# A change to a kernel

A Trainium2 kernel in raw Bass. Each change is traced through the code before it is run; then its result is given, and at the end why.

## The inputs

From the reference program:

~~~python
D_MODEL = 1024
BATCH = 1
SEQ = 1024
DEPTH = 1
DEC_BATCH = 8
DEC_SEQ = 4
PAST_LEN = 4096
PAGE_SIZE = 128
MLA_HEADS = 16
QK_NOPE = 64
QK_ROPE = 32
V_HEAD = 64
Q_LORA = 384
KV_LORA = 256
ROPE_THETA = 10000.0
Q_BLOCK = 128
ATTN_SCALE = (QK_NOPE + QK_ROPE) ** -0.5
SSM_EXPAND = 2
D_INNER = SSM_EXPAND * D_MODEL
SSM_HEADDIM = 64
SSM_HEADS = D_INNER // SSM_HEADDIM
SSM_GROUPS = 4
SSM_STATE = 128
CONV_WIDTH = 4
CONV_DIM = D_INNER + 2 * SSM_GROUPS * SSM_STATE
SSD_CHUNK = 256
D_FF = ((8 * D_MODEL // 3 + 255) // 256) * 256
ALPHA = (2.0 * DEPTH) ** 0.25
BETA = (8.0 * DEPTH) ** -0.25
IN_SPLITS = (Q_LORA, KV_LORA, QK_ROPE, D_INNER, CONV_DIM, SSM_HEADS, 2 * D_MODEL)
IN_OFFSETS = tuple(sum(IN_SPLITS[:i + 1]) for i in range(len(IN_SPLITS) - 1))
D_IN_PROJ = sum(IN_SPLITS)
kernel_name = "hybrid_mla_ssd_gated_deepnorm_step"
~~~

The reference program's inputs, by name, type and shape:

~~~text
x_prompt: float32 [1, 1024, 1024]
x_sample: float32 [8, 4, 1024]
cache_ckv: float32 [1, 320, 128, 256]
cache_kpe: float32 [1, 320, 128, 32]
state_ssm: float32 [1, 8, 32, 64, 128]
state_conv: float32 [1, 8, 3, 3072]
page_table: int32 [8, 32]
w_in: float32 [1, 1024, 7872]
b_gate: float32 [1, 2048]
q_norm_g: float32 [1, 384]
kv_norm_g: float32 [1, 256]
w_uq: float32 [1, 384, 1536]
w_ukv: float32 [1, 256, 2048]
conv_w: float32 [1, 4, 3072]
conv_b: float32 [1, 3072]
dt_bias: float32 [1, 32]
a_log: float32 [1, 32]
d_skip: float32 [1, 32]
ssm_norm_g: float32 [1, 2048]
w_branch_a: float32 [1, 1024, 1024]
w_branch_b: float32 [1, 2048, 1024]
w_out: float32 [1, 1024, 1024]
ln1_g: float32 [1, 1024]
ln1_b: float32 [1, 1024]
w_ffn_gate: float32 [1, 1024, 2816]
w_ffn_up: float32 [1, 1024, 2816]
w_ffn_down: float32 [1, 2816, 1024]
ln2_g: float32 [1, 1024]
ln2_b: float32 [1, 1024]
~~~

## The kernel

This version passes the check below. Parts that the changes do not touch are left out, as marked.

~~~python
from contextlib import ExitStack, contextmanager
import math
import numpy as np
import concourse.bass as bass
from concourse import mybir
F32 = mybir.dt.float32
F32R = mybir.dt.float32r
BF16 = mybir.dt.bfloat16
I32 = mybir.dt.int32
ALU = mybir.AluOpType
ACT = mybir.ActivationFunctionType
AX = mybir.AxisListType.X
P = 128
D_MODEL, SEQ, NB, NT = 1024, 1024, 8, 4
NS = NB * NT
TOK = SEQ + NS
CH = TOK // 3
HEADS, NOPE, ROPE, VH = 16, 64, 32, 64
QH = NOPE + ROPE
QL, KL = 384, 256
PAGE, PAST = 128, 4096
NPG = PAST // PAGE
DI, SH, SP_, SG, SN = 2048, 32, 64, 4, 128
# ... lines 24 to 26 left out
SCALE = QH ** -0.5
KT = D_MODEL // P
C_Q, C_KV, C_PE = 0, QL, QL + KL
# ... lines 30 to 33 left out
UNIT = 1024
RAW, SPLIT = 4, 2
class Tally:
    def __init__(self, sem):
        self.sem, self.n, self.loops = sem, 0, []
# ... lines 39 to 43 left out
    def adds(self, by):
        self.n += by
        return by
    def next(self, by=1):
        self.n += by
        return self.value()
    def same(self):
        return self.value()
    def held(self, by=1):
        self.n += by
        return self.value(by)
# ... lines 55 to 71 left out
TS = 88
LEAD = 6
# ... lines 74 to 86 stand in the diff
    s = np.arange(NS)
    same = (s[:, None] // NT == s[None, :] // NT)
    c["causal_s"] = np.zeros((P, NS))
# ... lines 90 to 105 left out
    parts = [c[n].reshape(P, -1).astype(np.float32) for n in names]
    where, at = {}, 0
# ... lines 108 to 115 left out
def build(nc, a, o, stop=99, debug=None):
    sems = {}
    taken = {"yt_full0": ("x_full0", 48), "yt_full1": ("x_full1", 32), "gt_full0": ("st_full", 48),
             "gt_full1": ("rope_full", 32), "tok_stored": ("x_stored", 32),
             "tok_turned": ("x_turned", 9), "g_hi": ("x_hi", 9), "g_split": ("x_split", 9),
             "affine_ready": ("keys_turned", 9), "scaled": ("keys_out", 9), "centred": ("crow_turned", 6),
# ... lines 122 to 129 stand in the diff
             "weights_turned": ("da_ready", 1), "keys_turned4": ("conv_done0", 12),
# ... lines 131 to 137 stand in the diff
        if name not in sems:
            sems[name] = nc.alloc_semaphore(name)
        return sems[name]
# ... lines 141 to 152 left out
        if debug is not None and name in debug:
# ... lines 154 to 167 left out
    raw = fixed("raw", [P, RAW, UNIT])
    whi = [fixed(f"whi{s}", [P, UNIT], F32R) for s in range(SPLIT)]
    wlo = [fixed(f"wlo{s}", [P, UNIT], F32R) for s in range(SPLIT)]
    table, where, _ = constants()
    cst = fixed("cst", [P, table.shape[1]])
    vecs = fixed("vecs", [P, 96])
    dskip = fixed("dskip", [P, DI // P])
    epsc = fixed("epsc", [P, 4])
    xhi = fixed("xhi", [P, KT, TOK], F32R)
    xlo = fixed("xlo", [P, KT, TOK], F32R)
    floor = fixed.at
    def const(name):
        at, n = where[name]
        return cst[:, at:at + n]
    ident, ones = const("ident"), const("ones")
    V_GATE, V_QN, V_KVN, V_SSM, V_L1G, V_L1B, V_L2G, V_L2B, V_END = 0, 16, 19, 21, 37, 45, 53, 61, 69
    ps = nc.alloc_psum_tensor("ps", [P, 8, 512], F32)
    def out3(b, n=P):
        return ps[0:n, 3 * b:3 * b + 3, 0:CH]
    def thirds(ap):
        return ap.rearrange("p (c n) -> p c n", c=3)
# ... lines 189 to 191 left out
    d_q = scratch("d_q", [HEADS, QH, TOK])
    d_k = scratch("d_k", [HEADS, NOPE, SEQ])
    d_v = scratch("d_v", [HEADS, P, SEQ // P * VH])
    d_kr = scratch("d_kr", [ROPE, TOK])
    d_kvs = scratch("d_kvs", [KL, NS])
# ... lines 197 to 201 left out
    w_in = a["w_in"][0]
# ... lines 203 to 205 left out
    ar = Arena(floor)
# ... lines 207 to 210 left out
    ar = Arena(floor)
    small = ar("small", [P, TOK])
    cq = ar("cq", [P, 3, TOK])
    ckv = ar("ckv", [P, 2, TOK])
    qn_hi, qn_lo = ar("qn_hi", [P, 3, TOK], F32R), ar("qn_lo", [P, 3, TOK], F32R)
    kn_hi, kn_lo = ar("kn_hi", [P, 2, TOK], F32R), ar("kn_lo", [P, 2, TOK], F32R)
    rope_t = ar("rope_t", [P, 2, TOK])
    sq = ar("sq", [P, 2, TOK])
    rs = ar("rs", [P, 2, TOK])
# ... lines 220 to 229 stand in the diff
    HG = SH // SG
    at_conv = floor + 6 * 64 * (-(-TOK * 4 // 64))
    NCONV = CONV // P
    ar = Arena(floor)
# ... lines 234 to 241 left out
    ar = Arena(at_conv)
# ... lines 243 to 263 left out
    ar = Arena(at_z)
# ... lines 265 to 271 left out
    ar = Arena(at_st)
# ... lines 273 to 275 left out
    ar = Arena(at_cw)
# ... lines 277 to 279 left out
    ar = Arena(at_cv)
# ... lines 281 to 283 left out
    ar = Arena(at_so)
    s_new = [ar(f"s_new{b}", [P, 4, P]) for b in range(NEWS)]
    assert ar.at <= at_ccol
    ar = Arena(at_ccol)
    s_xe[1] = ar("s_xe1", [P, HG, SP_])
    assert ar.at <= at_crow
    ar = Arena(at_crow)
# ... lines 291 to 294 left out
    ar = Arena(at_xo)
# ... lines 296 to 298 left out
    ar = Arena(low)
# ... lines 300 to 320 left out
    NBK = NPG // 2
    prb, prt = ar("prb", [P, NBK + 1, P]), ar("prt", [P, NBK + 1, P])
    oseq = ar("oseq", [P, NB, KL])
    ar = Arena(at_kvt)
# ... lines 325 to 327 left out
    ar = Arena(at_kvt)
# ... lines 329 to 331 left out
    ar = Arena(low)
# ... lines 333 to 341 left out
    ar = Arena(at_g)
# ... lines 343 to 347 left out
    ar = Arena(low)
# ... lines 349 to 357 left out
    part, gnorm = ar("part", [P, TOK]), [rsrow, ar("gnorm1", [P, TOK])]
    ar = Arena(low)
# ... lines 360 to 377 left out
    def _(sp):
        k = Counts()
        for name, by in credit.items():
            sp.sem_inc(sem(name), by)
        first = where["ones"][0] + where["ones"][1]
        sp.dma_start(cst[:, 0:first], a["table"][:, 0:first]).then_inc(sem("ident_full"), 16)
        unit = [0]
        def weights(pieces):
            s = unit[0] % RAW
            if unit[0] >= RAW:
                sp.wait_ge(sem("unit_split"), k["unit_split"].next())
            for view, src in pieces:
                sp.dma_start(view(raw[:, s]), src).then_inc(sem(f"raw_full{s}"), k[f"raw_full{s}"].adds(16))
            unit[0] += 1
        def columns(n):
            return lambda r: r.rearrange("p (k n) -> p k n", n=n)
        def tile_of(w, col, n=P):
            return w[:, bass.ds(col, n)].rearrange("(k p) n -> p k n", p=P)
# ... lines 396 to 400 left out
        for name, at, n in (("b_gate", V_GATE, 16), ("q_norm_g", V_QN, 3), ("kv_norm_g", V_KVN, 2),
                            ("ssm_norm_g", V_SSM, 16), ("ln1_g", V_L1G, 8), ("ln1_b", V_L1B, 8),
                            ("ln2_g", V_L2G, 8), ("ln2_b", V_L2B, 8)):
# ... lines 404 to 408 left out
        def small_unit():
            def part(j):
                return lambda r: r.rearrange("p (k n) -> p k n", n=P)[:, :, 32 * j:32 * j + 32]
# ... lines 412 to 424 stand in the diff
                weights([(lambda r: r[:, 0:3 * 2 * QH].rearrange("p (k n) -> p k n", k=3),
                          tile_of(w_uq, (i * 4 + j) * 2 * QH, 2 * QH))])
# ... lines 427 to 431 left out
        sp.wait_ge(sem("unit_done"), 14)
# ... lines 433 to 443 left out
        sp.wait_ge(sem("stored"), 48)
# ... lines 445 to 503 left out
                        sp.wait_ge(sem("stored"), 80)
# ... lines 505 to 513 left out
        sp.wait_ge(sem("unit_done"), 74)
# ... lines 515 to 602 left out
        for i in range(9):
            n = P if i < 8 else NS
            sp.wait_ge(sem("left_read"), k["left_read"].next())
            sp.wait_ge(sem("right_read"), k["right_read"].next())
            dst = o["y_prompt"][0, i * P:i * P + n, :] if i < 8 else o["y_sample"].rearrange("b t d -> (b t) d")
            sp.dma_start(dst, ytok[i][0:n, :]).then_inc(sem("tok_stored"), k["tok_stored"].adds(16))
        sp.wait_ge(sem("tok_stored"), k["tok_stored"].same())
    @block.gpsimd
    def _(pool):
        k = Counts()
        pool.memset(epsc[:, 0:1], 1e-6)
# ... lines 614 to 629 stand in the diff
                with looped(pool, turns, {k["unit_split"]: 4, k["unit_hi"]: 4, k["unit_done"]: 4} |
                            {k[f"raw_full{s}"]: 16 for s in range(RAW)}):
                    for u in range(first, first + RAW):
                        split(u % RAW, u % SPLIT)
            for u in range(end - rest, end):
                split(u % RAW, u % SPLIT)
# ... lines 636 to 650 stand in the diff
            pool.wait_ge(sem("unit_done"), k["unit_done"].next())
            src = raw[:, u % RAW].rearrange("p (k h c n) -> p k h c n", k=2, h=4, n=NOPE)
            hi, lo = (t[s][:, :].rearrange("p (k c h n) -> p k h c n", k=2, h=4, n=NOPE) for t in (whi, wlo))
            for j in range(2):
                last = pool.tensor_tensor(hi[:, j], src[:, j], ones[:, 0:1].unsqueeze(2).unsqueeze(3).broadcast_to([P, 4, 2, NOPE]), ALU.mult)
            last.then_inc(sem("unit_hi"), k["unit_hi"].adds(1))
            pool.wait_ge(sem("unit_hi"), k["unit_hi"].same())
# ... lines 658 to 665 stand in the diff
            split_keys_and_values(u, u % SPLIT)
        split_units(18, UNITS[2] + NCONV + 2)
# ... lines 668 to 729 left out
    def _(pe):
# ... lines 731 to 742 left out
        pe.transpose(ps[:, 6, 0:V_END], rows[:, :], ident[0:V_END, 0:V_END])
        pe.wait_ge(sem("drow_wide"), 1)
# ... lines 745 to 754 stand in the diff
                for c, (at, width) in enumerate(chunks):
                    last = pe.matmul(ps[0:m, 3 * b + c, 0:width], w(j), x[:, j, at:at + width],
# ... lines 757 to 796 stand in the diff
                pe.transpose(ps[0:n, 6 + i % 2, j * P:(j + 1) * P], ckv[:, j, i * P:i * P + n], ident[:, :])
            last = pe.transpose(ps[0:n, 6 + i % 2, KL:KL + ROPE], small[R0:R1, i * P:i * P + n], ident[R0:R1, R0:R1])
            last.then_inc(sem("keys_turned"), k["keys_turned"].adds(1))
        def keys_and_values(s):
# ... lines 801 to 807 stand in the diff
                for t in range(4 * half, 4 * half + 4):
                    if t % 2 == 0 and s:
                        pe.wait_ge(sem("v_read"), k["v_read"].next())
                    for i in range(6):
                        j, part = divmod(i, 3)
                        x, w = ((kn_hi, hi), (kn_lo, hi), (kn_hi, lo))[part]
                        last = pe.matmul(ps[:, VBANK[t // 2], t % 2 * 256:t % 2 * 256 + 256], x[:, j, t * P:(t + 1) * P], w[:, j * 512 + 256:(j + 1) * 512],
                                         start=i == 0, stop=i == 5)
# ... lines 816 to 828 stand in the diff
        pe.wait_ge(sem("keys_out"), k["keys_out"].next(2))
# ... lines 830 to 858 left out
        last = pe.matmul(ps[0:NS, 6, 256:288], const("same_s")[0:NS], da[0:NS, 8], start=True, stop=True)
# ... lines 860 to 867 left out
        last = pe.matmul(ps[0:SH, 7, 0:NS], da[0:NS, 8, :], const("causal_s")[0:NS], start=True, stop=True)
# ... lines 869 to 881 left out
        def third():
# ... lines 883 to 889 left out
                pe.wait_ge(sem("out_free0"), k["out_free0"].next())
            for i in range(3 * KT):
                j, part = divmod(i, 3)
# ... lines 893 to 895 left out
            done = "unit_done" if c == 2 else "third_done"
# ... lines 897 to 902 left out
                pe.wait_ge(sem("bt_read"), k["bt_read"].next())
                pe.wait_ge(sem("cb_read"), k["cb_read"].next())
            else:
                pe.wait_ge(sem("out_free1"), k["out_free1"].next())
# ... lines 907 to 909 left out
            pe.matmul(ps[0:n, BC, P:P + n], s_b[l][:, 0:n], s_c[l][:, 0:n], start=True, stop=True).then_inc(sem("pre_ready"), k["pre_ready"].adds(1))
# ... lines 911 to 917 left out
            pe.matmul(ps[:, PR, :], s_bt[b][:, :], s_xe[b][:, :].rearrange("p h q -> p (h q)"), start=True, stop=True).then_inc(sem("prod_ready"), k["prod_ready"].adds(1))
# ... lines 919 to 1003 left out
        pe.wait_ge(sem("bf_ready"), k["bf_ready"].next(2))
# ... lines 1005 to 1059 left out
        pe.wait_ge(sem("bt_read"), k["bt_read"].next())
        pe.wait_ge(sem("cb_read"), k["cb_read"].next())
# ... lines 1062 to 1087 left out
                last.then_inc(sem("uk_turned"), k["uk_turned"].adds(1))
        pe.wait_ge(sem("uk_ready"), k["uk_ready"].next(8))
# ... lines 1090 to 1092 left out
        last.then_inc(sem("lat_ready"), k["lat_ready"].adds(1))
        def turn_keys(b, i, first=False):
# ... lines 1095 to 1190 left out
        out_free[0] = "res_free"
        def group_sums():
            pe.wait_ge(sem("row_read"), k["row_read"].same())
            pe.wait_ge(sem("squares_added"), k["squares_added"].next())
# ... lines 1195 to 1210 left out
        def group_half(s, b, half, ready=None):
# ... lines 1212 to 1241 left out
        def unit_third(u, c, ready=None):
# ... lines 1243 to 1252 left out
            last.then_inc(sem("unit_done" if c == 2 else "third_ok"), k["unit_done" if c == 2 else "third_ok"].adds(1))
# ... lines 1254 to 1259 left out
            pe.wait_ge(sem("squares_added"), k["squares_added"].next())
# ... lines 1261 to 1292 left out
        def gate_and_up(ready=None):
            for u in range(4):
                dense(u, u % 2, ahi, alo, KT, ready=ready if u == 0 else None)
        def down(v):
            pe.wait_ge(sem("f_split"), k["f_split"].next(2))
            for s in range(2):
                pe.wait_ge(sem("unit_split"), k["unit_split"].next())
                for e in range(4):
                    pe.wait_ge(sem(f"res_free{e % 2}"), k[f"res_free{e % 2}"].next())
                    view = lambda t: lambda j: t[:, j * 512 + e * P:j * 512 + (e + 1) * P]
# ... lines 1303 to 1312 left out
        def last_down(c, e0, e1):
            for e in range(e0, e1):
# ... lines 1315 to 1317 left out
                    pe.wait_ge(sem("part_read"), k["part_read"].next())
                for i in range(6):
                    j, part = divmod(i, 3)
# ... lines 1321 to 1323 left out
                last.then_inc(sem("part_done"), k["part_done"].adds(1))
        thirds_scaled = [0]
        def by_token(i):
            n = P if i < 8 else NS
            if i == 0:
                pe.wait_ge(sem("part_read"), k["part_read"].next(6))
            if i >= 3:
                pe.wait_ge(sem("left_read"), k["left_read"].next())
                pe.wait_ge(sem("right_read"), k["right_read"].next())
            while thirds_scaled[0] * CH < i * P + n:
                pe.wait_ge(sem("affine_ready"), k["affine_ready"].next(KT))
# ... lines 1335 to 1358 left out
    def _(act):
        k = Counts()
        def x_hi(b, at, n):
            act.wait_ge(sem("x_turned"), k["x_turned"].next())
            src = ps[:, 2 * b:2 * b + 2, :].rearrange("p a n -> p (a n)")[:, 0:KT * n].rearrange("p (j n) -> p j n", n=n)
            act.activation(xhi[:, :, bass.ds(at, n)], src, ACT.Copy).then_inc(sem("x_hi"), k["x_hi"].adds(1))
        for t in range(8):
            x_hi(t % 2, t * P, P)
        x_hi(0, SEQ, NS)
# ... lines 1368 to 1394 stand in the diff
            act.wait_ge(sem("keys_out"), k["keys_out"].next())
# ... lines 1396 to 1420 stand in the diff
        act.wait_ge(sem("keys_turned"), k["keys_turned"].next(9))
        for s in range(4):
            for half, b in enumerate((0, 1)):
# ... lines 1424 to 1426 left out
                act.activation(kvh[b], src, ACT.Copy).then_inc(sem(f"out_free{b}"), k[f"out_free{b}"].adds(1))
                act.wait_ge(sem(f"out_free{b}"), k[f"out_free{b}"].same())
# ... lines 1429 to 1439 left out
        def conv_out(n):
            b, tile = n % 2, (n + DI // P) % NCONV
            act.wait_ge(sem("unit_done"), k["unit_done"].next())
            act.activation(thirds(xraw[b][:, CW - 1:]), out3(b), ACT.Copy).then_inc(sem(f"out_free{b}"), k[f"out_free{b}"].adds(1))
# ... lines 1444 to 1448 left out
        def x_out(half):
            act.wait_ge(sem("x_whole"), k["x_whole"].next(4))
            act.dma_start(d_x[half * 4 * P:(half + 1) * 4 * P].rearrange("(j p) n -> p j n", p=P), xo[:, :, :]).then_inc(sem("x_stored"), k["x_stored"].adds(16))
# ... lines 1452 to 1481 left out
        def third_out():
            u, c = divmod(thirds_done[0], 3)
            thirds_done[0] += 1
            done = "unit_done" if c == 2 else "third_done"
# ... lines 1486 to 1488 left out
            func, bias = (ACT.Silu, 0.0) if u < 16 else (ACT.Sigmoid, vecs[:, V_GATE + u - 16:V_GATE + u - 15])
            act.activation(zo[u % 2][:, c * CH:(c + 1) * CH], ps[:, c, 0:CH], func, bias=bias).then_inc(sem(f"third_free{c}"), k[f"third_free{c}"].adds(1))
            if c == 2:
                for i in range(3):
                    act.wait_ge(sem(f"third_free{i}"), k[f"third_free{i}"].same())
                dst = d_z[u * P:(u + 1) * P, :] if u < 16 else d_g[(u - 16) * P:(u - 15) * P, :]
# ... lines 1495 to 1500 left out
            act.wait_ge(sem("pre_ready"), k["pre_ready"].next())
            act.activation(s_bt[b][0:n, :], ps[0:n, 4, 0:P], ACT.Copy).then_inc(sem("bt_read"), k["bt_read"].adds(1))
# ... lines 1503 to 1546 left out
        act.wait_ge(sem("stored"), k["stored"].same())
# ... lines 1548 to 1607 left out
            act.wait_ge(sem("uk_turned"), k["uk_turned"].next())
            act.activation(ukt[:, 2 * i:2 * i + 2, :].rearrange("p h c -> p (h c)"), ps[0:NOPE, i, :], ACT.Copy).then_inc(sem("uk_ready"), k["uk_ready"].adds(1))
        act.wait_ge(sem("lat_ready"), k["lat_ready"].next())
        for j in range(2):
            act.activation(qall[:, :, j, :].rearrange("p b (h t) -> p b h t", t=NT),
                                               ps[:, j, :].rearrange("p (h b t) -> p b h t", h=HEADS, t=NT), ACT.Copy).then_inc(sem("qlat_ready"), k["qlat_ready"].adds(1))
# ... lines 1614 to 1645 left out
            act.dma_start(d_att[:, SEQ:TOK].rearrange("(j p) n -> p j n", p=P), oats[:, :, :]).then_inc(sem("stored"), k["stored"].adds(16))
            act.wait_ge(sem("stored"), k["stored"].same())
# ... lines 1648 to 1667 left out
        done = UNITS[6]
# ... lines 1669 to 1671 left out
            act.wait_ge(sem("unit_done"), done + 12 + 4 * g)
# ... lines 1673 to 1679 left out
                act.wait_ge(sem("unit_done"), done + 20 + e)
# ... lines 1681 to 1693 left out
        def root_of(c):
            act.wait_ge(sem("sums_done"), k["sums_done"].next())
            n = CH // TS
            act.activation(stat[0:TS, c * n:(c + 1) * n], ps[0:TS, 7, CH:CH + n], ACT.Sqrt, bias=epsc[0:TS, 1:2],
                           scale=1.0 / D_MODEL).then_inc(sem("rooted"), k["rooted"].adds(1))
# ... lines 1699 to 1721 left out
            act.wait_ge(sem("unit_done"), k["unit_done"].next())
            act.activation(thirds(fg[j]), out3(0), ACT.Silu).then_inc(sem("res_free0"), k["res_free0"].adds(1))
            act.wait_ge(sem("unit_done"), k["unit_done"].next())
# ... lines 1725 to 1743 left out
            act.activation(ytok[i][0:n, 0:512], ps[0:n, 2 * (i % 3), :], ACT.Copy).then_inc(sem("left_read"), k["left_read"].adds(1))
# ... lines 1745 to 1765 left out
    def _(dve):
        k = Counts()
        def x_lo(b, at, n):
            dve.wait_ge(sem("x_hi"), k["x_hi"].next())
            src = ps[:, 2 * b:2 * b + 2, :].rearrange("p a n -> p (a n)")[:, 0:KT * n].rearrange("p (j n) -> p j n", n=n)
            dve.tensor_tensor(xlo[:, :, bass.ds(at, n)], src,
                                               xhi[:, :, bass.ds(at, n)].bitcast(F32), ALU.subtract).then_inc(sem("x_split"), k["x_split"].adds(1))
# ... lines 1773 to 1776 left out
        dve.tensor_copy(drow2[:, :].rearrange("p (a b) -> p a b", a=2),
                        drow[:, :].unsqueeze(2).broadcast_to([16, 2, 64])).then_inc(sem("drow_wide"), 1)
        dve.wait_ge(sem("vecs_turned"), 1)
# ... lines 1780 to 1792 stand in the diff
                dve.tensor_tensor(lo[:, j], t[:, j], hi[:, j].bitcast(F32), ALU.subtract).then_inc(sem(f"{name}_split"), k[f"{name}_split"].adds(1))
        def square(to, src):
            dve.tensor_tensor(sq[:, to], src, src, ALU.mult).then_inc(step.sem, step.adds(1))
            dve.wait_ge(step.sem, step.same())
        def add_squares(to, last):
            name = "sq_ready" if last else "dve_step"
# ... lines 1799 to 1842 stand in the diff
            dve.wait_ge(sem(f"keys_stored{i % 2}"), k[f"keys_stored{i % 2}"].held(32))
# ... lines 1844 to 1855 stand in the diff
            k[f"out_free{b}"].n = SET_USES
        for s in range(4):
            for name in (("q_stored0", "q_stored1") if s == 0 else ("keys_stored0", "keys_stored1") if s == 1 else (f"v_stored{s % 2}",)):
                dve.wait_ge(sem(name), k[name].same() if s < 2 else 32)
            for v, bank in enumerate(VBANK):
                if v < 3:
                    dve.wait_ge(sem("v_turned"), k["v_turned"].next())
                else:
                    dve.wait_ge(sem("unit_done"), 14 + s + 1)
# ... lines 1865 to 1872 left out
            dve.memset(xraw[b][:, 0:CW - 1], 0.0).then_inc(sem("dve_step"), k["dve_step"].adds(1))
        dve.wait_ge(sem("cw_ready"), k["cw_ready"].same())
        dve.wait_ge(sem("dve_step"), k["dve_step"].same())
        def conv_tile(n):
# ... lines 1877 to 1879 left out
            dve.wait_ge(sem(f"out_free{b}"), k[f"out_free{b}"].next())
            dve.wait_ge(sem(f"cv_free{b}"), k[f"cv_free{b}"].held())
            dve.tensor_copy(xs7[b][:, :, 0:3], cw[:, t, 5:29].rearrange("p (s t) -> p s t", t=3)).then_inc(step.sem, step.adds(1))
            dve.tensor_copy(xs7[b][:, :, 3:7], xraw[b][:, 3 + SEQ:].rearrange("p (s t) -> p s t", t=NT)).then_inc(step.sem, step.adds(1))
            dve.tensor_copy(ccol[:, t, 0:3], xraw[b][:, SEQ:SEQ + 3]).then_inc(step.sem, step.adds(1))
            dve.tensor_scalar(cv[b][:, 0:SEQ], xraw[b][:, 0:SEQ], tap(0), tap(4), ALU.mult, ALU.add).then_inc(sem("conv_a"), k["conv_a"].adds(1))
            dve.wait_ge(step.sem, step.same())
            dve.tensor_copy(ccol[:, t, 3:27].rearrange("p (s t) -> p s t", t=3), xs7[b][:, :, 4:7]).then_inc(step.sem, step.adds(1))
            dve.tensor_scalar(sample, xs7[b][:, :, 0:NT], tap(0), tap(4), ALU.mult, ALU.add).then_inc(sem("conv_a"), k["conv_a"].adds(1))
# ... lines 1889 to 1964 left out
            dve.wait_ge(sem("pre_ready"), k["pre_ready"].next())
            xt = ps[0:n, 3, :].rearrange("p (h q) -> p h q", q=SP_)
            dve.tensor_tensor(s_xd[b][0:n], xt, wide(dt_, SP_), ALU.mult).then_inc(sem("xd_ready"), k["xd_ready"].adds(1))
            dve.wait_ge(sem("bt_read"), k["bt_read"].next())
# ... lines 1969 to 1976 left out
            dve.wait_ge(sem("cb_read"), k["cb_read"].same())
# ... lines 1978 to 1992 left out
            dve.wait_ge(sem("prod_ready"), k["prod_ready"].next())
# ... lines 1994 to 2005 left out
                dve.wait_ge(sem("stored"), 80)
# ... lines 2007 to 2047 left out
        dve.wait_ge(sem("unit_done"), 74)
        dve.tensor_copy(ident_b[:, :], ident).then_inc(sem("bf_ready"), k["bf_ready"].adds(1))
        dve.tensor_copy(after_b[:, :], const("after")).then_inc(sem("bf_ready"), k["bf_ready"].adds(1))
# ... lines 2051 to 2118 left out
        dve.wait_ge(sem("qlat_ready"), k["qlat_ready"].next(2))
# ... lines 2120 to 2188 left out
            dve.tensor_tensor(sq4[0], sq4[0], sq4[2], ALU.add).then_inc(sem("squares_added"), k["squares_added"].adds(1))
# ... lines 2190 to 2318 left out
        def add_squares(n):
            for h in (4, 2, 1):
                dve.wait_ge(sem("squared") if h == 4 else step.sem, k["squared"].next(2) if h == 4 else step.same())
                total = k["squares_added"] if h == 1 else step
                dve.tensor_tensor(sqb[n][:, 0:h, :], sqb[n][:, 0:h, :], sqb[n][:, h:2 * h, :], ALU.add).then_inc(total.sem, total.adds(1))
# ... lines 2324 to 2453 left out
~~~

## The check

Each version is built for the chip and then run in the instruction-level simulator with its race detector on. The run must end, and the outputs must be finite and agree with the reference within bounds. A version can fail by a data race, a semaphore race, a deadlock, NaN or inf, wrong values, a read of memory that it has not written, or a refusal by the build. The simulator fills memory that was never written with NaN and refuses most reads of bytes that still belong to an earlier tile.

## Change 1, to the kernel above

~~~diff
--- before.py
+++ after.py
@@ -74,13 +74,12 @@
 UNITS = {1: 6, 2: 18, 3: 74, 4: 74, 5: 74, 6: 74}
 TOTAL_UNITS = 74 + 6 * 4 + 8 + 6 * (FF // 256)
 def constants():
-    half = ROPE // 2
     inv = (np.float32(10000.0) ** (-np.arange(0, ROPE, 2, dtype=np.float32) / np.float32(ROPE))).astype(np.float32)
     pos = np.concatenate([np.arange(SEQ), np.tile(PAST + np.arange(NT), NB)]).astype(np.float32)
     ang = (inv[:, None] * pos[None, :]).astype(np.float32)
     rope = np.zeros((2, P, TOK), np.float32)
-    rope[0, NOPE:QH] = np.tile(np.cos(ang), (2, 1))
-    rope[1, QH:QH + half], rope[1, QH + half:P] = -np.sin(ang), np.sin(ang)
+    rope[0, 0:QH] = np.tile(np.cos(ang), (6, 1))
+    rope[1, NOPE:P] = np.tile(np.concatenate([-np.sin(ang), np.sin(ang)]), (2, 1))
     c = {"ident": np.eye(P), "ones": np.ones((P, P))}
     at = np.arange(P)
     c["causal"] = (at[:, None] <= at[None, :]) * 1.0
@@ -122,8 +121,8 @@
              "mean_ready": ("crow_ready", 6), "srow_ready": ("kn_split", 2), "yg_ready": ("qn_split", 3),
              "f_hi": ("cw_ready", 2), "f_split": ("st_turned", 2), "ssq_ready": ("sq_ready", 2), "ssq_used": ("sq_used", 2),
              "res_half": ("x_whole", 8), "res_free0": ("half_done", 8), "res_free1": ("key_turned", 1),
-             "yt_free0": ("qn_normed", 3), "yt_free1": ("kn_normed", 2), "gt_free0": ("q_turned", 16),
-             "gt_free1": ("v_turned", 12), "step_full2": ("keys_stored0", 192), "step_full3": ("keys_stored1", 160), "third_done": ("q_stored0", 144),
+             "yt_free0": ("qn_normed", 3), "yt_free1": ("kn_normed", 2), "gt_free0": ("q_turned", 8),
+             "gt_free1": ("v_turned", 12), "step_full2": ("keys_stored0", 192), "step_full3": ("keys_stored1", 160), "third_done": ("q_stored0", 272),
              "si_full2": ("k_stored0", 80), "si_full3": ("k_stored1", 80),
              "new_stored2": ("v_stored0", 48), "new_stored3": ("v_stored1", 48), "state_read": ("kn_hi", 2), "xe_ready": ("drow_wide", 1), "xd_ready": ("vecs_turned", 1),
              "pads_ready": ("prep_read", 3), "new_ready": ("sums_ready", 1), "kv_used": ("dt_turned", 1),
@@ -131,7 +130,8 @@
              "inv_ready": ("e_ready", 32), "n_ready": ("dm_ready", 36),
              "third_ok": ("sub_done", 8), "mu_ready": ("act_turned", 2), "squared": ("v_read", 16), "sums_done": ("act_ready", 3),
              "rooted": ("rows_ready", 1), "inverted": ("rate_ready", 1), "row_ready": ("abs_ready", 1), "row_read": ("u_exp", 1),
-             "part_done": ("pre_ready", 36), "part_read": ("cb_read", 36), "squares_added": ("bf_ready", 2), "left_read": ("bt_read", 36), "right_read": ("prod_ready", 32)}
+             "part_done": ("pre_ready", 36), "part_read": ("cb_read", 36), "squares_added": ("bf_ready", 2), "left_read": ("bt_read", 36), "uk_turned": ("norm_rooted", 2), "uk_ready": ("norm_inverted", 2), "lat_ready": ("norm_row", 6),
+             "qlat_ready": ("norm_read", 6), "right_read": ("prod_ready", 32)}
     def sem(name):
         if name in taken:
             return sem(taken[name][0])
@@ -220,10 +220,11 @@
     tokst = [sq[:, b, 0:KL + ROPE] for b in range(2)]
     qh = [cq[:, 0], cq[:, 1]]
     kvh = [ckv[:, b, 0:SEQ] for b in range(2)]
-    rot = [rs[:, 0], ar("rot1", [P, TOK])]
+    rot, qr = rs[:, 1], [rs[:, 0], ar("qr1", [P, TOK])]
+    nstat, ninv = ar("nstat", [P, TOK // TS]), ar("ninv", [P, TOK // TS])
     vst = [t.rearrange("p a n -> p (a n)")[:, 0:4 * 512].rearrange("p (h a n) -> p h a n", h=4, n=VH) for t in (cq[:, 0:2], sq[:, :])]
     R2 = P
-    SET_USES = 24
+    SET_USES = 15
     VBANK = (2, 6, 5, 7)
     R0, R1 = NOPE, QH
     low = floor - 2 * 64 * (-(-KT * TOK * 4 // 64))
@@ -412,13 +413,13 @@
             weights([(part(0), tile_of(w_in, C_DT, 32)), (part(1), tile_of(w_in, C_DT, 32)),
                      (part(2), tile_of(w_in, C_PE, 32))] +
                     [(lambda r, h=h: part(3)(r)[:, :, 16 * h:16 * h + 16], tile_of(w_in, C_PE + 16 * (1 - h), 16)) for h in range(2)])
-        small_unit()
+        for j in range(2):
+            weights([(columns(P), tile_of(w_in, C_KV + j * P))])
         for j in range(3):
             weights([(columns(P), tile_of(w_in, C_Q + j * P))])
+        small_unit()
         sp.dma_start(cst[:, first:], a["table"][:, first:]).then_inc(sem("cst_full"), 16)
-        for j in range(2):
-            weights([(columns(P), tile_of(w_in, C_KV + j * P))])
-        for j, (r0, r1) in enumerate(((R0, R1), (R1, R2))):
+        for j, (r0, r1) in enumerate(((0, R1), (R0, R2))):
             sp.dma_start(rope_t[r0:r1, j, :], a["rope"][j, r0:r1, :]).then_inc(sem("rope_full"), k["rope_full"].adds(16))
         with looped(sp, 2, {k["unit_split"]: 4} | {k[f"raw_full{s}"]: 16 for s in range(RAW)}) as i:
             for j in range(4):
@@ -614,16 +615,16 @@
         pool.memset(epsc[:, 2:3], 1e-6 / SCALE ** 2)
         pool.memset(epsc[:, 1:2], 1e-5).then_inc(sem("eps_ready"), 1)
         pool.wait_ge(sem("ident_full"), 16)
-        def split(u, s, first=False):
-            pool.wait_ge(sem(f"raw_full{u}"), k[f"raw_full{u}"].next(16 * (5 if first else 1)))
+        def split(u, s, pieces=1):
+            pool.wait_ge(sem(f"raw_full{u}"), k[f"raw_full{u}"].next(16 * pieces))
             if k["unit_split"].n >= SPLIT or k["unit_split"].loops:
                 pool.wait_ge(sem("unit_done"), k["unit_done"].next())
             pool.tensor_tensor(whi[s][:, :], raw[:, u], ones[:, 0:1].broadcast_to([P, UNIT]), ALU.mult).then_inc(sem("unit_hi"), k["unit_hi"].adds(1))
             pool.wait_ge(sem("unit_hi"), k["unit_hi"].same())
             pool.tensor_tensor(wlo[s][:, :], raw[:, u], whi[s][:, :].bitcast(F32), ALU.subtract).then_inc(sem("unit_split"), k["unit_split"].adds(1))
-        split(0, 0, True)
-        for u in range(1, 4):
+        for u in range(5):
             split(u % RAW, u % SPLIT)
+        split(5 % RAW, 5 % SPLIT, 5)
         def split_units(first, end):
             turns, rest = divmod(end - first, RAW)
             if turns:
@@ -636,15 +637,18 @@
         def split_queries(u, s):
             pool.wait_ge(sem(f"raw_full{u % RAW}"), k[f"raw_full{u % RAW}"].next(16))
             pool.wait_ge(sem("unit_done"), k["unit_done"].next())
-            src = raw[:, u % RAW, 0:6 * QH].rearrange("p (a n) -> p a n", n=QH)
-            hi, lo = (t[s][:, 0:6 * P].rearrange("p (a n) -> p a n", n=P) for t in (whi, wlo))
-            parts = ((slice(0, QH), slice(0, QH)), (slice(QH, QH + 16), slice(NOPE + 16, QH)), (slice(QH + 16, P), slice(NOPE, NOPE + 16)))
-            for dst, at in parts:
-                last = pool.tensor_tensor(hi[:, :, dst], src[:, :, at], ones[:, 0:1].unsqueeze(2).broadcast_to([P, 6, at.stop - at.start]), ALU.mult)
+            src = raw[:, u % RAW, 0:6 * QH].rearrange("p (k h n) -> p k h n", k=3, n=QH)
+            def part(t, at, n):
+                return t[s][:, 0:6 * P].rearrange("p (k n) -> p k n", k=3)[:, :, at:at + 2 * n].rearrange("p k (h n) -> p k h n", h=2)
+            parts = ((0, NOPE, slice(0, NOPE), slice(0, NOPE)), (P, ROPE, slice(0, ROPE), slice(NOPE, QH)),
+                     (P + 2 * ROPE, ROPE, slice(0, 16), slice(NOPE + 16, QH)), (P + 2 * ROPE, ROPE, slice(16, ROPE), slice(NOPE, NOPE + 16)))
+            for first, n, dst, at in parts:
+                last = pool.tensor_tensor(part(whi, first, n)[:, :, :, dst], src[:, :, :, at],
+                                          ones[:, 0:1].unsqueeze(2).unsqueeze(3).broadcast_to([P, 3, 2, at.stop - at.start]), ALU.mult)
             last.then_inc(sem("unit_hi"), k["unit_hi"].adds(1))
             pool.wait_ge(sem("unit_hi"), k["unit_hi"].same())
-            for dst, at in parts:
-                last = pool.tensor_tensor(lo[:, :, dst], src[:, :, at], hi[:, :, dst].bitcast(F32), ALU.subtract)
+            for first, n, dst, at in parts:
+                last = pool.tensor_tensor(part(wlo, first, n)[:, :, :, dst], src[:, :, :, at], part(whi, first, n)[:, :, :, dst].bitcast(F32), ALU.subtract)
             last.then_inc(sem("unit_split"), k["unit_split"].adds(1))
         def split_keys_and_values(u, s):
             pool.wait_ge(sem(f"raw_full{u % RAW}"), k[f"raw_full{u % RAW}"].next(16))
@@ -658,8 +662,6 @@
             for j in range(2):
                 last = pool.tensor_tensor(lo[:, j], src[:, j], hi[:, j].bitcast(F32), ALU.subtract)
             last.then_inc(sem("unit_split"), k["unit_split"].adds(1))
-        for u in range(4, 6):
-            split(u % RAW, u % SPLIT)
         for u in range(6, 14):
             split_queries(u, u % SPLIT)
         for u in range(14, 18):
@@ -745,10 +747,12 @@
         pe.transpose(ps[:, 6, 128:144], drow2[:, :], ident[0:16, 0:16]).then_inc(sem("vecs_turned"), 1)
         pe.wait_ge(sem("x_split"), k["x_split"].next(2))
         out_free = ["out_free"]
-        def products(b, hi, lo, xh, xl, kt, chunks, m=P, ready=None):
+        def products(b, hi, lo, xh, xl, kt, chunks, m=P, ready=None, between={}):
             n = 3 * kt
             for i in range(n):
                 j, part = i // 3, i % 3
+                if i in between:
+                    between[i]()
                 if ready and part == 0:
                     pe.wait_ge(sem(ready(j)), k[ready(j)].next())
                 w, x = ((hi, xh), (hi, xl), (lo, xh))[part]
@@ -757,40 +761,57 @@
                                      start=i == 0, stop=i == n - 1)
             return last
         all_tokens = [(c * CH, CH) for c in range(3)]
-        def dense(u, b, xh, xl, kt, wait_free=True, ready=None):
+        def dense(u, b, xh, xl, kt, wait_free=True, ready=None, between={}):
             pe.wait_ge(sem("unit_split"), k["unit_split"].next())
             if wait_free:
                 pe.wait_ge(sem(f"{out_free[0]}{b}"), k[f"{out_free[0]}{b}"].next())
             s = u % SPLIT
             view = lambda t: lambda j: t[:, j * P:(j + 1) * P]
-            products(b, view(whi[s]), view(wlo[s]), xh, xl, kt, all_tokens, ready=ready).then_inc(sem("unit_done"), k["unit_done"].adds(1))
-        owed, uses = {}, [0]
-        def bank_set(releases):
+            products(b, view(whi[s]), view(wlo[s]), xh, xl, kt, all_tokens, ready=ready, between=between).then_inc(sem("unit_done"), k["unit_done"].adds(1))
+        uses = [0]
+        def bank_set():
             b = uses[0] % 2
-            if b in owed:
-                pe.wait_ge(sem(f"out_free{b}"), k[f"out_free{b}"].next(owed[b]))
-            owed[b] = releases
+            if uses[0] >= 2:
+                pe.wait_ge(sem(f"out_free{b}"), k[f"out_free{b}"].next())
             uses[0] += 1
             return b
-        def sum_rows(i):
-            b = bank_set(1)
+        def norm_sums(i):
             pe.wait_ge(sem("sq_ready"), k["sq_ready"].next())
-            for c, (at, width) in enumerate(all_tokens):
-                last = pe.matmul(ps[:, 3 * b + c, 0:width], ones, sq[:, i, at:at + width], start=True, stop=True)
+            if i:
+                pe.wait_ge(sem("norm_read"), k["norm_read"].next(2))
+            for t in range(TOK // TS):
+                last = pe.matmul(ps[0:TS, 6, CH + t:CH + t + 1], sq[:, 0, t * TS:(t + 1) * TS], ones[:, 0:1], start=True, stop=True)
             last.then_inc(sem("sq_used"), k["sq_used"].adds(1))
+        def norm_rows(c):
+            if c == 0:
+                pe.wait_ge(sem("norm_inverted"), k["norm_inverted"].next())
+            if c == 2:
+                pe.wait_ge(sem("norm_read"), k["norm_read"].next())
+            for t in range(CH // TS):
+                at = c * (CH // TS) + t
+                last = pe.matmul(ps[:, 7 - c % 2, t * TS:(t + 1) * TS], ninv[0:TS, at:at + 1].broadcast_to([TS, P]), ident[0:TS, 0:TS],
+                                 start=True, stop=True)
+            last.then_inc(sem("norm_row"), k["norm_row"].adds(1))
+        def first_rows():
+            norm_rows(0)
+            norm_rows(1)
+        def norm_between(i):
+            return {8: lambda: norm_sums(i), 12: first_rows, 16: lambda: norm_rows(2)}
         def query_pair(p):
             pe.wait_ge(sem("unit_split"), k["unit_split"].next())
-            for h in range(2):
-                b = bank_set(2)
-                view = lambda t: lambda j: t[:, (j * 2 + h) * P:(j * 2 + h + 1) * P]
+            for part, at in enumerate((P, 0)):
+                b = bank_set()
+                view = lambda t: lambda j: t[:, j * 2 * P + at:j * 2 * P + at + P]
                 last = products(b, view(whi[p % 2]), view(wlo[p % 2]), qn_hi, qn_lo, 3, all_tokens,
-                                ready=(lambda j: "qn_split") if p == h == 0 else None)
-                last.then_inc(sem("half_done" if h == 0 else "unit_done"), k["half_done" if h == 0 else "unit_done"].adds(1))
+                                ready=(lambda j: "qn_split") if p == part == 0 else None)
+                done = "unit_done" if part else "half_done"
+                last.then_inc(sem(done), k[done].adds(1))
         def key_tile(i):
             n = P if i < 8 else NS
             if i == 0:
                 pe.wait_ge(sem("kn_normed"), k["kn_normed"].next(2))
                 pe.wait_ge(sem("key_turned"), k["key_turned"].next(1))
+                pe.wait_ge(sem("norm_read"), k["norm_read"].next(2))
             if i >= 2:
                 pe.wait_ge(sem("keys_out"), k["keys_out"].next())
             for j in range(2):
@@ -801,7 +822,7 @@
             pe.wait_ge(sem("unit_split"), k["unit_split"].next())
             hi, lo = whi[s % 2], wlo[s % 2]
             for half in range(2):
-                b = bank_set(1)
+                b = bank_set()
                 view = lambda t: lambda j: t[:, j * 512 + half * P:j * 512 + (half + 1) * P]
                 last = products(b, view(hi), view(lo), kn_hi, kn_lo, 2, [(0, 512), (512, 512)])
                 last.then_inc(sem("sub_done"), k["sub_done"].adds(1))
@@ -816,13 +837,9 @@
                     if t % 2:
                         last.then_inc(sem("v_turned" if t < 7 else "unit_done"), k["v_turned" if t < 7 else "unit_done"].adds(1))
         for u in range(6):
-            if u == 5:
-                sum_rows(0)
-            dense(u, bank_set(1), xhi, xlo, KT, wait_free=False)
+            dense(u, bank_set(), xhi, xlo, KT, wait_free=False, between=norm_between(u // 3) if u in (2, 5) else {})
         for p in range(8):
             query_pair(p)
-            if p == 0:
-                sum_rows(1)
             for i in range(2 * (p - 3), min(2 * (p - 3) + 2, 9)) if p >= 3 else ():
                 key_tile(i)
         pe.wait_ge(sem("kn_split"), k["kn_split"].next(2))
@@ -1368,27 +1385,26 @@
         def small_tile(b, to):
             act.wait_ge(sem("unit_done"), k["unit_done"].next())
             act.activation(thirds(to), out3(b), ACT.Copy).then_inc(sem(f"out_free{b}"), k[f"out_free{b}"].adds(1))
-        def norm_root(j, n):
+        def norm_root(i, n):
             act.wait_ge(sem("sq_used"), k["sq_used"].next())
-            act.activation(thirds(rs[:, j]), out3(1), ACT.Sqrt, bias=epsc[:, 0:1] if j else epsc[:, 2:3],
-                           scale=1.0 / n if j else 1.0 / (n * SCALE ** 2)).then_inc(sem("out_free1"), k["out_free1"].adds(1))
+            act.activation(nstat[0:TS, :], ps[0:TS, 6, CH:CH + TOK // TS], ACT.Sqrt, bias=epsc[0:TS, 2 * i:2 * i + 1],
+                           scale=1.0 / (n * SCALE ** 2) if i else 1.0 / n).then_inc(sem("norm_rooted"), k["norm_rooted"].adds(1))
         def upper(name, t, hi, n):
             for j in range(n):
                 act.wait_ge(sem(f"{name}_normed"), k[f"{name}_normed"].next())
                 act.activation(hi[:, j], t[:, j], ACT.Copy).then_inc(sem(f"{name}_hi"), k[f"{name}_hi"].adds(1))
-        def head_sets(p):
-            return (1, 0) if p == 0 else (0, 1)
         def query_pair(p):
-            for h, b in enumerate(head_sets(p)):
-                done = "half_done" if h == 0 else "unit_done"
-                act.wait_ge(sem(done), k[done].next())
-                act.wait_ge(sem(f"q_stored{b}"), k[f"q_stored{b}"].same())
-                act.activation(thirds(qh[b][0:NOPE]), out3(b, NOPE), ACT.Copy).then_inc(sem(f"out_free{b}"), k[f"out_free{b}"].adds(1))
-                k[f"out_free{b}"].n += 1
-            for h, b in enumerate(head_sets(p)):
-                act.wait_ge(sem("q_turned"), k["q_turned"].next())
-                act.wait_ge(sem(f"out_free{b}"), k[f"out_free{b}"].same())
-                act.dma_start(d_q[2 * p + h], qh[b][0:QH]).then_inc(sem(f"q_stored{b}"), k[f"q_stored{b}"].adds(16))
+            b = p % 2
+            act.wait_ge(sem("unit_done"), k["unit_done"].next())
+            act.wait_ge(sem(f"q_stored{b}"), k[f"q_stored{b}"].same())
+            act.activation(thirds(qh[b]), out3(1), ACT.Copy).then_inc(sem("out_free1"), k["out_free1"].adds(1))
+            k["out_free0"].n += 1
+            act.wait_ge(sem("q_turned"), k["q_turned"].next())
+            for h in range(2):
+                act.dma_start(d_q[2 * p + h, NOPE:QH], qr[b][ROPE * h:ROPE * h + ROPE]).then_inc(sem(f"q_stored{b}"), k[f"q_stored{b}"].adds(16))
+            act.wait_ge(sem("out_free1"), k["out_free1"].same())
+            for h in range(2):
+                act.dma_start(d_q[2 * p + h, 0:NOPE], qh[b][NOPE * h:NOPE * h + NOPE]).then_inc(sem(f"q_stored{b}"), k[f"q_stored{b}"].adds(16))
         def key_tile(i):
             n = P if i < 8 else NS
             to = (o_ckv[0][i * P:i * P + n, :], o_kpe[0][i * P:i * P + n, :]) if i < 8 else (o_ckv[1], o_kpe[1])
@@ -1396,25 +1412,25 @@
             for part, dst in zip((tokst[i % 2][0:n, 0:KL], tokst[i % 2][0:n, KL:KL + ROPE]), to):
                 act.dma_start(dst, part).then_inc(sem(f"keys_stored{i % 2}"), k[f"keys_stored{i % 2}"].adds(16))
         act.wait_ge(sem("vecs_ready"), 2)
-        small_tile(0, small[:, :])
-        act.wait_ge(sem("out_free0"), k["out_free0"].same())
+        small_tile(0, ckv[:, 0])
+        small_tile(1, ckv[:, 1])
+        norm_root(0, KL)
+        small_tile(0, cq[:, 0])
+        upper("kn", ckv, kn_hi, 2)
+        act.dma_start(d_kvs.rearrange("(k p) n -> p k n", p=P), ckv[:, :, SEQ:TOK]).then_inc(sem("stored"), k["stored"].adds(16))
+        small_tile(1, cq[:, 1])
+        small_tile(0, cq[:, 2])
+        norm_root(1, QL)
+        upper("qn", cq, qn_hi, 3)
+        small_tile(1, small[:, :])
+        act.wait_ge(sem("out_free1"), k["out_free1"].same())
         act.dma_start(d_small, small[0:SH, :]).then_inc(sem("stored"), k["stored"].adds(16))
-        for u, to in enumerate((cq[:, 0], cq[:, 1], cq[:, 2], ckv[:, 0])):
-            small_tile((u + 1) % 2, to)
-        norm_root(0, QL)
-        upper("qn", cq, qn_hi, 3)
-        small_tile(0, ckv[:, 1])
-        act.wait_ge(sem("key_turned"), k["key_turned"].next())
-        act.dma_start(d_kr, small[R0:R1, :]).then_inc(sem("stored"), k["stored"].adds(16))
         act.wait_ge(sem("qn_split"), k["qn_split"].next(3))
         for p in range(8):
             query_pair(p)
             if p == 0:
-                norm_root(1, KL)
-            elif p == 1:
-                upper("kn", ckv, kn_hi, 2)
-                act.wait_ge(sem("kn_normed"), k["kn_normed"].same())
-                act.dma_start(d_kvs.rearrange("(k p) n -> p k n", p=P), ckv[:, :, SEQ:TOK]).then_inc(sem("stored"), k["stored"].adds(16))
+                act.wait_ge(sem("key_turned"), k["key_turned"].next())
+                act.dma_start(d_kr, small[R0:R1, :]).then_inc(sem("stored"), k["stored"].adds(16))
             for i in range(2 * (p - 3), min(2 * (p - 3) + 2, 9)) if p >= 3 else ():
                 key_tile(i)
         act.wait_ge(sem("kn_split"), k["kn_split"].next(2))
@@ -1780,13 +1796,20 @@
         dve.tensor_copy(vecs[:, 0:V_END], ps[:, 6, 0:V_END]).then_inc(sem("vecs_ready"), 1)
         dve.tensor_copy(dskip[:, :], ps[:, 6, 128:144]).then_inc(sem("vecs_ready"), 1)
         step = k["dve_step"]
-        def norm(name, b, by, r, t, n, g):
-            dve.wait_ge(sem(f"out_free{b}"), by)
-            dve.reciprocal(rs[:, r], rs[:, r]).then_inc(step.sem, step.adds(1))
-            dve.wait_ge(step.sem, step.same())
-            for j in range(n):
-                dve.scalar_tensor_tensor(out=t[:, j], in0=t[:, j], scalar=vecs[:, g + j:g + j + 1], in1=rs[:, r],
-                                         op0=ALU.mult, op1=ALU.mult).then_inc(sem(f"{name}_normed"), k[f"{name}_normed"].adds(1))
+        def norm(name, t, n, g):
+            dve.wait_ge(sem("norm_rooted"), k["norm_rooted"].next())
+            dve.reciprocal(ninv[0:TS, :], nstat[0:TS, :]).then_inc(sem("norm_inverted"), k["norm_inverted"].adds(1))
+            for c in range(3):
+                at = slice(c * CH, (c + 1) * CH)
+                dve.wait_ge(sem("norm_row"), k["norm_row"].next())
+                for j in range(n):
+                    last = dve.scalar_tensor_tensor(out=t[:, j, at], in0=t[:, j, at], scalar=vecs[:, g + j:g + j + 1], in1=ps[:, 7 - c % 2, 0:CH],
+                                                    op0=ALU.mult, op1=ALU.mult)
+                    if c == 2 and j < n - 1:
+                        last.then_inc(sem(f"{name}_normed"), k[f"{name}_normed"].adds(1))
+                last.then_inc(sem("norm_read"), k["norm_read"].adds(1))
+            dve.wait_ge(sem("norm_read"), k["norm_read"].same())
+            dve.nop().then_inc(sem(f"{name}_normed"), k[f"{name}_normed"].adds(1))
         def lower(name, t, lo, hi, n):
             for j in range(n):
                 dve.wait_ge(sem(f"{name}_hi"), k[f"{name}_hi"].next())
@@ -1799,44 +1822,39 @@
             dve.tensor_tensor(sq[:, to], sq[:, to], sq[:, 1 - to], ALU.add).then_inc(sem(name), k[name].adds(1))
             if not last:
                 dve.wait_ge(step.sem, step.same())
+        dve.wait_ge(sem("out_free0"), 1)
+        square(0, ckv[:, 0])
         dve.wait_ge(sem("out_free1"), 1)
+        square(1, ckv[:, 1])
+        add_squares(0, True)
+        norm("kn", ckv, 2, V_KVN)
+        dve.wait_ge(sem("out_free0"), 2)
+        dve.wait_ge(sem("sq_used"), k["sq_used"].next())
         square(0, cq[:, 0])
-        dve.wait_ge(sem("out_free0"), 2)
+        lower("kn", ckv, kn_lo, kn_hi, 2)
+        dve.wait_ge(sem("out_free1"), 2)
         square(1, cq[:, 1])
         add_squares(0, False)
-        dve.wait_ge(sem("out_free1"), 2)
+        dve.wait_ge(sem("out_free0"), 3)
         square(1, cq[:, 2])
         add_squares(0, True)
-        dve.wait_ge(sem("sq_ready"), k["sq_ready"].same())
-        dve.wait_ge(sem("vecs_ready"), 2)
-        norm("qn", 1, 3, 0, cq, 3, V_QN)
+        norm("qn", cq, 3, V_QN)
         lower("qn", cq, qn_lo, qn_hi, 3)
-        dve.wait_ge(sem("rope_full"), k["rope_full"].next(32))
-        dve.wait_ge(sem("qn_split"), k["qn_split"].same())
-        dve.tensor_tensor(rot[0][R0:R1], small[R1:R2, :], rope_t[R1:R2, 1], ALU.mult).then_inc(step.sem, step.adds(1))
-        dve.tensor_tensor(small[R0:R1, :], small[R0:R1, :], rope_t[R0:R1, 0], ALU.mult).then_inc(step.sem, step.adds(1))
-        dve.wait_ge(step.sem, step.same())
-        dve.tensor_tensor(small[R0:R1, :], small[R0:R1, :], rot[0][R0:R1], ALU.add).then_inc(sem("key_turned"), k["key_turned"].adds(1))
-        dve.wait_ge(sem("out_free0"), 3)
-        square(1, ckv[:, 0])
-        dve.wait_ge(sem("out_free0"), 4)
-        dve.wait_ge(sem("sq_used"), k["sq_used"].next())
-        square(0, ckv[:, 1])
-        add_squares(1, True)
         def rotate(p):
-            for h, b in enumerate((1, 0) if p == 0 else (0, 1)):
-                done = "half_done" if h == 0 else "unit_done"
-                dve.wait_ge(sem(done), p + 1 if h == 0 else 6 + p + 1)
-                dve.wait_ge(sem(f"q_stored{b}"), k[f"q_stored{b}"].held(16))
-                dve.tensor_tensor(thirds(rot[b][R0:R1]), ps[R1:R2, 3 * b:3 * b + 3, 0:CH], thirds(rope_t[R1:R2, 1]), ALU.mult).then_inc(step.sem, step.adds(1))
-                dve.tensor_tensor(thirds(qh[b][R0:R1]), ps[R0:R1, 3 * b:3 * b + 3, 0:CH], thirds(rope_t[R0:R1, 0]),
-                                  ALU.mult).then_inc(sem(f"out_free{b}"), k[f"out_free{b}"].adds(1))
-                k[f"out_free{b}"].n = 0
-                dve.wait_ge(step.sem, step.same())
-                dve.wait_ge(sem(f"out_free{b}"), turned_by(p, b))
-                dve.tensor_tensor(qh[b][R0:R1], qh[b][R0:R1], rot[b][R0:R1], ALU.add).then_inc(sem("q_turned"), k["q_turned"].adds(1))
-        def turned_by(p, b):
-            return 4 + 2 * (p + 1) if b == 0 else 3 + 2 * (p + 1) + (p > 0)
+            to = qr[p % 2][0:NOPE]
+            dve.wait_ge(sem("half_done"), p + 1)
+            dve.wait_ge(sem(f"q_stored{p % 2}"), k[f"q_stored{p % 2}"].held(64))
+            dve.tensor_tensor(thirds(rot[0:NOPE]), ps[NOPE:P, 0:3, 0:CH], thirds(rope_t[NOPE:P, 1]), ALU.mult).then_inc(step.sem, step.adds(1))
+            dve.tensor_tensor(thirds(to), ps[0:NOPE, 0:3, 0:CH], thirds(rope_t[0:NOPE, 0]), ALU.mult).then_inc(sem("out_free0"), 1)
+            dve.wait_ge(step.sem, step.same())
+            dve.wait_ge(sem("out_free0"), 3 + p + 1)
+            dve.tensor_tensor(to, to, rot[0:NOPE], ALU.add).then_inc(sem("q_turned"), k["q_turned"].adds(1))
+        def turn_key():
+            dve.wait_ge(sem("out_free1"), 3)
+            dve.tensor_tensor(rot[R0:R1], small[R1:R2, :], rope_t[R1:R2, 1], ALU.mult).then_inc(step.sem, step.adds(1))
+            dve.tensor_tensor(small[R0:R1, :], small[R0:R1, :], rope_t[R0:R1, 0], ALU.mult).then_inc(step.sem, step.adds(1))
+            dve.wait_ge(step.sem, step.same())
+            dve.tensor_tensor(small[R0:R1, :], small[R0:R1, :], rot[R0:R1], ALU.add).then_inc(sem("key_turned"), k["key_turned"].adds(1))
         def key_tile(i):
             n = P if i < 8 else NS
             dve.wait_ge(sem("keys_turned"), k["keys_turned"].next())
@@ -1844,12 +1862,11 @@
             if i == 0:
                 dve.wait_ge(sem("sq_used"), k["sq_used"].next())
             dve.tensor_copy(tokst[i % 2][0:n], ps[0:n, 6 + i % 2, 0:KL + ROPE]).then_inc(sem("keys_out"), k["keys_out"].adds(1))
+        dve.wait_ge(sem("rope_full"), k["rope_full"].next(32))
         for p in range(8):
             rotate(p)
-            if p == 1:
-                norm("kn", 1, 6, 1, ckv, 2, V_KVN)
-            elif p == 2:
-                lower("kn", ckv, kn_lo, kn_hi, 2)
+            if p == 0:
+                turn_key()
             for i in range(2 * (p - 3), min(2 * (p - 3) + 2, 9)) if p >= 3 else ():
                 key_tile(i)
         for b in range(2):
~~~

### Trace

1. The diff, hunk by hunk.
- `constants`: cos in `rope[0, 0:96]`, signed sin in `rope[1, 64:128]`.
- `taken`: offsets `gt_free0` 8 and `third_done` 272; four names now share `norm_rooted`, `norm_inverted`, `norm_row`, `norm_read`.
- Buffers: one `rot`, two `qr`, `nstat`, `ninv`; `SET_USES` 15.
- SP: order becomes two C_KV units, three C_Q, small; table remainder later; rope rows wider.
- Pool: `split` takes `pieces`; `split_queries` repacks pairs as nope, rope, swapped rope.
- PE: `between`, `norm_sums`, `norm_rows` on banks 6 and 7; simpler `bank_set`; `query_pair` by part.
- ACT: new tile order, `norm_root` on 12 columns, one copy and four DMAs per pair.
- DVE: `norm` by thirds, `rotate` for two heads at once, `turn_key`.

2. Rope constants. `np.tile(np.cos(ang), (6, 1))` is 6·16 = 96 rows; `concatenate` gives 32 rows, tiled twice 64, filling 64:128. The DMAs load rows 0:96 and 64:128. `rotate` reads `rope_t[0:64, 0]` and `rope_t[64:128, 1]`; `turn_key` reads 64:96 of plane 0 and 96:128 of plane 1. All are loaded, and `rope_full` still totals 32, the offset of `gt_full1`.

3. Weight units. Unit 5 uses raw slot 1 and has five DMAs, adding 80 to `raw_full1`; `split(5 % RAW, 5 % SPLIT, 5)` waits for 80 more. Units 0 to 4 have one piece each. Pool waits `unit_done` for units 2 to 5, values 1 to 4, as many as before. Does the later `cst_full` DMA make a cycle? SP first needs `unit_split` 2, which splits 0 and 1 reach from `raw_full` and `ident_full` alone. No cycle in printed lines.

4. Query repack. Each k has 256 columns: nope at 64h in 0:128, rope at 128+32h, swapped at 192+32h. Four parts cover all 256. Shape [128,3,2,w] has the rank of `split_keys_and_values`. PE takes `j * 2 * P + at`, with `at` 128 first and 0 second. Every column read is written, and the swapped rows pair with (-sin, sin): x1·cos − x2·sin, then x2·cos + x1·sin. Correct.

5. Bank sets. Units 0 to 5 alternate sets 0 and 1. Query part 0 has `uses` 6, 8, …, so set 0; part 1 set 1. Set 0 releases: ACT 3 (ckv0, cq0, cq2), `rotate` 8, kv 4, total 15. Set 1: ACT 3, pairs 8, kv 4, total 15. PE waits for set 0: unit 2 at 1, unit 4 at 2, pair 0 at 3, pair 1 at 4, the first kv half at 11 = 3+8, the last at 14; the next `dense` asks 15. `SET_USES = 15` matches. ACT keeps its tally with `k["out_free0"].n += 1`. Nothing disagrees.

6. Norm handshake, first trip. DVE squares ckv after `out_free0` 1 and `out_free1` 1, giving `sq_ready` 1. PE at i = 8 of unit 2 writes `ps[0:88, 6, 352:364]` and gives `sq_used` 1. ACT has done both ckv tiles, roots into `nstat`, `norm_rooted` 1. DVE's reciprocal gives `norm_inverted` 1. PE at i = 12 writes bank 7, then bank 6 columns 0:352. At i = 16 it waits `norm_read` 1 before bank 7 again. DVE third c = 2 waits `norm_row` 3. No engine waits on something behind it: ACT's wait for unit 2's completion comes after `norm_root(0)`.

7. Second trip. `norm_sums(1)` waits `norm_read` 3, so banks 6 and 7 are free. DVE overwrites `sq[:, 0]` only after `sq_used` 1. Then `norm_rows(2)` waits 4, and `key_tile(0)` waits 6. ACT's second `nstat` write needs `sq_used` 2, which follows `norm_read` 3, hence the first reciprocal. Totals are 2, 2, 6, 6: exactly the new offsets. Since the old uses of these semaphores are consumed, PE's `uk_ready` wait is 10 and DVE's `qlat_ready` wait 8.

8. Does an inserted matmul disturb the open group? Per the Trainium skill's PSUM page, `first_mm` clears one bank's bits. Unit 2 accumulates in banks 0:3 and unit 5 in 3:6; the norm uses 6 and 7. Within those, every small matmul is complete on its own (`start=True, stop=True`), so cleared bits cost nothing. ACT's read of bank 6 ends before `norm_rows(1)` through `norm_rooted` then `norm_inverted`.

9. Operands. `ninv[0:88, at:at+1].broadcast_to([TS, P])` is fp32 stationary with contraction 88 against `ident[0:88, 0:88]`: [128,88] of inverses. `norm_sums` has stationary [128,88] and moving [128,1]. In `norm`, only `in1` is PSUM, within the one-PSUM-input rule. Scales: i = 0 uses 1e-6 and 1/n; i = 1 uses column 2 and 1/(n·SCALE²), giving SCALE/rms for queries. Correct.

10. `normed` signals. For c = 2, j < n−1 increments `normed`; the last j increments `norm_read`. The `nop` follows a wait on `norm_read`, so it is not a bare sequencer signal; totals stay 2 and 3. Earlier thirds of tile j are earlier on DVE's queue, which the Trainium skill's PSUM page calls strict FIFO, and their columns precede the signalling instruction. The removed `vecs_ready` wait: ACT waits it before any tile, and `norm_rooted` carries that to DVE.

11. `rotate`. p = 0: `half_done` 1, banks 0:3 read, `out_free0` 4 = 3+0+1, add into `qr[0]`. p = 7: 11. `step` covers `rot`, `out_free0` covers `to`. PSUM and rope inputs start together at 64 or 0. `qr[p % 2]` reuse waits for pair p−2's four DMAs: 64, as `held(64)`. Does the unchanged credit of 16 fit? The left-out tally lines hide the arithmetic, but 144 was 128+16 and 272 is 256+16; likewise the untouched 192 is 160+32 and `v_stored` waits 32 for one store after its credit. A tally starting at the credit and `held` looking back by its argument gives 16, then 80, as needed.

12. One `rot` serves every pair. Is pair 2's write over pair 1's read ordered? Both are DVE instructions; there is no semaphore between the add and the next multiply. The earlier one reads and the later one writes. Stale data would need a read-after-write, and that case is waited. The queue is strict FIFO and the vector page says a next op starts after the pipe empties unless not held; the earlier read therefore leads at each element. The small remaining doubt is how the detector treats it. `turn_key` uses rows 64:96, disjoint from 0:64.

13. ACT pairs. `qh` overlays `cq`, but ACT waits `qn_split` 3 first. `qh[b]` is rewritten after `q_stored` of pair p−2. DMAs of `qr` follow `q_turned`, those of `qh` follow `out_free1`. Rows 0:64 and 64:96 of both heads are stored. `stored` is d_kvs, d_small, d_kr, still 48; d_kvs follows both `kn_normed` waits inside `upper`. `turn_key` waits `out_free1` 3, the small tile.

14. Ranking: no printed count, bank or layout disagrees. The riskiest new access is the interleaved use of banks 6 and 7, closed by `pe.wait_ge(sem("norm_read"), …)` at 1, 3, 4 and 6. Residual doubt lies in the unsignalled `rot` reuse and the left-out credit lines. The forecast is a pass.

Verdict before the run: it passes the check (chance of passing: 80 in 100).

### Result

The version failed with a data race.

~~~text
RaceCondition: Single-core race (core 0)
WRITE(rs_76) without proper synchronization with prior op READ(rs_76) which is DVE instruction #51, but this WRITE is only synchronized with DVE instructions through #50.
Prior Instruction I-17829 : DVE TensorTensor wait:S[out_free0]>=5 out=[dt.float32@qr1_77_set:[[1056, 64], [1, 1056]]] in=[dt.float32@qr1_77_set:[[1056, 64], [1, 1056]], dt.float32@rs_76_set+1056:[[2112, 64], [1, 1056]]] op=AluOpType.add  update:S[q_turned]++1
Current Instruction I-17832 : DVE TensorTensor wait:S[q_stored0]>=80 out=[dt.float32@rs_76_set+1056:[[2112, 64], [1, 1056]]] in=[dt.float32@ps_set+262144:[[4096, 64], [512, 3], [1, 352]], dt.float32@rope_t_74_set+136224:[[2112, 64], [1, 1056]]] op=AluOpType.mult  update:S[dve_step]++1
~~~

## Trying a fix

The message names pair 2's multiply, I-17832 (it waits for `q_stored0` 80), which overwrites `rot`, plane 1 of `rs`. Pair 1's add, I-17829 (`out_free0` 5), read it as DVE instruction #51, and the writer's waits reach only #50. The change set this off with the line `rot, qr = rs[:, 1], …`, one `rot` for all pairs. Step 12 saw the missing wait but took queue order for enough. Between pairs 0 and 1, the `dve_step` wait in `turn_key` follows the add and covers it; later pairs have no such wait. With a single `rot`, the repair must order each add before the next multiply. The add already raises `q_turned`, so one wait inside `rotate` serves every pair without a second buffer or a new count.

~~~diff
--- before.py
+++ after.py
@@ -1845,4 +1845,6 @@
             dve.wait_ge(sem("half_done"), p + 1)
             dve.wait_ge(sem(f"q_stored{p % 2}"), k[f"q_stored{p % 2}"].held(64))
+            if p:
+                dve.wait_ge(sem("q_turned"), k["q_turned"].same())
             dve.tensor_tensor(thirds(rot[0:NOPE]), ps[NOPE:P, 0:3, 0:CH], thirds(rope_t[NOPE:P, 1]), ALU.mult).then_inc(step.sem, step.adds(1))
             dve.tensor_tensor(thirds(to), ps[0:NOPE, 0:3, 0:CH], thirds(rope_t[0:NOPE, 0]), ALU.mult).then_inc(sem("out_free0"), 1)
~~~

For pair p the wait asks for p, raised by the p adds already queued on DVE, so it needs nothing from later work and cannot deadlock. The next increment is ordered after the wait, and `q_turned` still ends at 8, the offset of `gt_free0`. No buffer grows. The remaining risk is a second fault after pair 2 that this race hid, in the key tiles or in left-out code over `rs`; printed counts give no sign of one. Chance of passing: 85 in 100.

The patched version passed the check.

The pass confirms that one `q_turned` wait in `rotate` closes the reported race and that no second fault of the check was behind it; the patched version was not run on a chip. The patch cures the fault and keeps the single `rot`. Another place would be two `rot` buffers alternating with `qr`, if room could be found for one more buffer.

## Why change 1 failed

The message gives the rule: DVE queue order alone does not synchronise a write with an earlier read. Before the change `rot[b]` alternated with `qh[b]`, and `held(16)` waited for the store behind the same buffer's add.

On a chip the Trainium skill's VectorE model has the multiply held: `rope_t[NOPE:P, 1]` starts in quadrant 2, the add's first SBUF input in quadrant 0. By that model only the checker objects.

The trace in hindsight. Step 12 reached the right buffer and closed it wrongly. It quoted strict FIFO and the emptying pipe, held that "Stale data would need a read-after-write", and left as "small remaining doubt" what decides the check: whether the detector takes queue order as synchronisation for a write after a read.

The printed code gave a hint. In `add_squares(0, False)` DVE waits on `step` after an add that reads `sq[:, 1]`, before the next `square(1, ...)` overwrites it. Counting the `q_stored` chain for `rot`, as step 11 did for `qr`, shows it lagging two pairs while `rot` is reused after one. The patched version waits on the add itself.

Step 12's chip argument was loose as well: it named the held rule without applying the start quadrants, which give the ordering by that model. Step 14 ranked the bank 6 and 7 handshake, which it rightly called closed, above the `rot` reuse, and its forecast of a pass was false.

To carry over. When two alternating scratch buffers on one engine become one, find a completion wait that covers the last reader before each rewrite. A wait tied to a sibling that still alternates lags one use too far, and this detector does not accept DVE queue order for a write after a read.
